# Two-layer trunk with recurrent scans, windowed attention and an MLP

A Trainium2 kernel in Tile, and a series of changes to it. Each change is traced through the code, then its result is given.

The kernel keeps features on partitions and 768 tokens (256 context, 512 latent) on the free dimension. Projections split weights and activations into a high and a low F32R part and add three matmuls per 128-row slice in PSUM, one accumulator for each token segment. Layer 0 builds a chunked recurrence for two directions: `triangles` and `inverse` prepare 32 by 32 inverses, and `prepare`, `step` and `outputs` walk blocks of 64 tokens while the state passes through PSUM. `modulation` is a generator that `project` advances, so its loads and matmuls lie between projections. Tile pools with tags and `bufs` counts give out the SBUF and PSUM slots, and Tile derives the semaphores that order the engines.

## The inputs

The reference program's inputs, by name, type and shape:

~~~text
x: float32 [1, 512, 1024]
c: float32 [1, 1024]
ctx: float32 [1, 256, 1024]
c_ctx: float32 [1024]
w_mod: float32 [2, 1024, 6144]
b_mod: float32 [2, 6144]
norm_mix: float32 [2, 1024]
norm_mlp: float32 [2, 1024]
w_out: float32 [2, 1024, 1024]
mlp_w1: float32 [2, 1024, 4096]
mlp_w2: float32 [2, 4096, 1024]
final_norm: float32 [1024]
ab_w_in: float32 [1, 1024, 2688]
a_q_norm: float32 [1, 64]
a_k_norm: float32 [1, 64]
b_mu_prev: float32 [1, 1920]
b_mu_next: float32 [1, 1920]
b_w0: float32 [1, 2, 512]
b_w2: float32 [1, 2, 64, 512]
b_a0: float32 [1, 2, 512]
b_a2: float32 [1, 2, 64, 512]
b_g2: float32 [1, 128, 512]
b_k_k: float32 [1, 512]
b_k_a: float32 [1, 512]
b_r_k: float32 [1, 8, 64]
b_ln_w: float32 [1, 512]
b_ln_b: float32 [1, 512]
cd_w_in: float32 [1, 1024, 2320]
c_sink: float32 [1, 8]
d_conv_w: float32 [1, 5, 1024]
d_conv_b: float32 [1, 1024]
d_dt_bias: float32 [1, 2, 8]
d_A_log: float32 [1, 2, 8]
d_D: float32 [1, 8]
d_norm_w: float32 [1, 512]
~~~

## The kernel

This version passes the check below. Parts that the changes do not touch are left out, as marked.

~~~python
import math
from contextlib import ExitStack
import numpy as np
import concourse.bass as bass
import concourse.tile as tile
from concourse import mybir
from concourse._compat import with_exitstack
F32 = mybir.dt.float32
F32R = mybir.dt.float32r
AF = mybir.ActivationFunctionType
ALU = mybir.AluOpType
AX = mybir.AxisListType
PSUM = bass.MemoryType.PSUM
DRAM = bass.MemoryType.DRAM
P = 128
D = 1024
KT = 8
NCTX = 256
NLAT = 512
NT = NCTX + NLAT
NTT = NT // P
MLPG = 8
EPS = 1e-6
GN_EPS = 64e-5
DECAY = math.exp(-0.5)
C = 32
NCH = NT // C
NB = NT // 64
WINDOW = 128
CTX_SEG = (0, NCTX, 1)
LAT_SEG = (NCTX, NLAT, 0)
HALVES = (slice(0, 64), slice(64, 128))
TILES = ((0, 1, 2, 3, 4, 5), (1, 0, 5, 4, 3, 2))
BLOCKS = (tuple(range(NB)), (3, 2, 1, 0, 11, 10, 9, 8, 7, 6, 5, 4))
F1_ORDER = ["B0", "B1", "C0", "C1", "x0", "x1", "x2", "x3", "k", "v", "q0", "q1", "q2", "q3"]
CONV_INDEX = {n: i for i, n in enumerate(["x0", "x1", "x2", "x3", "B0", "B1", "C0", "C1"])}
F_ORDER = ["wd", "ad", "gd"] + [f"{n}{p}" for p in range(4) for n in "krv"]
F_INDEX = {n: i for i, n in enumerate(
    ["r0", "r1", "r2", "r3", "k0", "k1", "k2", "k3", "v0", "v1", "v2", "v3", "wd", "ad", "gd"])}
class Cols:
    def __init__(self):
        self.at, self.parts, self.n = {}, [], 0
    def add(self, name, a):
        a = np.asarray(a)
        a = a.reshape(P, -1)
        self.at[name] = (self.n, a.shape[1])
        self.parts.append(a)
        self.n += a.shape[1]
    def array(self):
        return np.ascontiguousarray(np.concatenate(self.parts, axis=1))
def feat(a):
    a = np.asarray(a)
    a = a.reshape(a.shape[:-1] + (a.shape[-1] // P, P))
    return np.moveaxis(a, -1, 0).reshape(P, -1)
def constants():
# ... lines 56 to 74 left out
    s = p % 32
    t = np.arange(32)
    head, slot = p // 64, (p // 32) % 2
    own = (head[:, None] == np.arange(2)[None, :])[:, :, None]
    for dr in (0, 1):
        isk = slot == dr
        sgn = np.where(isk, 1.0, -1.0).astype(f)
        if dr == 0:
            inc, exc = t[None, :] >= s[:, None], t[None, :] > s[:, None]
        else:
            inc, exc = t[None, :] <= s[:, None], t[None, :] < s[:, None]
        c.add(f"rmask{dr}", (own * inc[:, None, :] * sgn[:, None, None]).astype(f))
        c.add(f"kmask{dr}", (own * (exc & isk[:, None])[:, None, :]).astype(f))
        c.add(f"sgn{dr}", sgn)
# ... lines 89 to 118 left out
    def rows(a):
        return np.broadcast_to(np.asarray(a).reshape(1, -1), (P, np.asarray(a).size))
# ... lines 121 to 125 left out
QPERM = np.concatenate([np.concatenate([np.arange(64) + 64 * h, np.arange(64) + 64 * (h + 4)]) for h in range(4)])
YPERM = np.arange(512).reshape(2, 2, 2, 64).transpose(0, 2, 1, 3).reshape(-1)
def tiles_k(w):
    k, n = w.shape
    return np.ascontiguousarray(w.reshape(k // P, P, n // P, P).transpose(2, 1, 0, 3).reshape(n // P, P, k))
def pack(i):
# ... lines 132 to 151 left out
    o["windt"] = np.ascontiguousarray(w[:, 2304:].reshape(KT, P, 16).transpose(1, 0, 2).reshape(P, KT * 16))
    rows = [np.concatenate([QPERM, 512 + n]) for n in (YPERM, np.arange(512))]
    o["wout"] = np.stack([tiles_k(i["w_out"][l][rows[l]]) for l in range(2)])
    o["w1"] = np.stack([tiles_k(i["mlp_w1"][l]) for l in range(2)])
    w2 = i["mlp_w2"].reshape(2, MLPG, 4, P, 4, 2, P)
    o["w2"] = np.ascontiguousarray(w2.transpose(0, 1, 4, 3, 5, 2, 6).reshape(2, MLPG, 4, P, 1024))
    return o
INVS = 'GVV'
FILL = '[[],[q_[3]],[q_[2]],[aqk,avv,q_[0],q_[1]]]'
AMODS = [1,2]
BMODS = []
MODS = [1]*30
@with_exitstack
def tile_trunk(ctx: ExitStack, tc: tile.TileContext, t: dict, out, cc: Cols, pc: Cols):
    nc = tc.nc
    V, A, G, T = nc.vector, nc.scalar, nc.gpsimd, nc.tensor
    def pool(name, bufs=1, space=bass.MemoryType.SB, stack=ctx, side="left"):
        waits = "pool" if space == DRAM else "tile"
        return stack.enter_context(tc.tile_pool(name=name, bufs=bufs, space=space, side=side, reuse_waits=waits))
    uid = [0]
    def u(s):
        uid[0] += 1
        return f"{s}_{uid[0]}"
# ... lines 175 to 177 left out
    cst = cp.tile([P, cc.n], F32, name="cst")
    par = cp.tile([P, pc.n], F32, name="par")
    nc.sync.dma_start(par, t["par"])
    nc.scalar.dma_start(cst[:, 0:256], t["const"][:, 0:256])
    def K(name, a=0, n=None):
        s, w = cc.at[name]
        return cst[:, s + a:s + (w if n is None else a + n)]
    def Q(name, a=0, n=None):
        s, w = pc.at[name]
        return par[:, s + a:s + (w if n is None else a + n)]
    ident, ones = K("ident"), K("ones")
    banks = {}
    def psum_pool(stack, side="left", **tags):
        for tag, v in tags.items():
            banks[tag] = v if isinstance(v, str) else (pool(u(f"ps_{tag}"), 1, PSUM, stack, side),) + v + (tag,)
    def psum(tag, name):
        if isinstance(banks[tag], str):
            tag = banks[tag]
        v = banks[tag]
        if isinstance(v, list):
            v.append(v.pop(0))
            v = v[0]
        p, bufs, n, tag = v
        return p.tile([P, 512 * n], F32, tag=tag, name=u(name), bufs=bufs)
    def split(hi, lo, src, lo_eng=None):
        A.activation(out=hi, in_=src, func=AF.Copy)
        (lo_eng or V).tensor_tensor(out=lo, in0=src, in1=hi.bitcast(F32), op=ALU.subtract)
    def weight(src, n=1024, pool=None):
        raw = wp.tile([P, 1024], F32, tag="wraw", name=u("wraw"), bufs=3)[:, 0:n]
        nc.sync.dma_start(raw, src)
        hi = (pool or wp).tile([P, 1024], F32R, tag="whi", name=u("whi"), bufs=3 if pool else 2)[:, 0:n]
        lo = (pool or wp).tile([P, 1024], F32R, tag="wlo", name=u("wlo"), bufs=3 if pool else 2)[:, 0:n]
        split(hi, lo, raw)
        return hi, lo
    SEGS = (CTX_SEG, LAT_SEG)
    def cols2(seg):
        return slice(256 + seg[0], 256 + seg[0] + seg[1])
    class Split:
        def __init__(self, tags, name):
            self.parts = {s[0]: psum(tag, name)[:, 0:s[1]] for tag, s in zip(tags, SEGS)}
        def __call__(self, s):
            return self.parts[s[0]]
    def part(ps, s):
        return ps(s) if isinstance(ps, Split) else ps[:, cols2(s)]
    def tokens(s):
        return slice(s[0], s[0] + s[1])
    def product(items, xh, xl, ks, segs, first=True, last=True, k0=0):
        n = len(ks)
        for sg in segs:
            for j, k in enumerate(ks):
                for ps, (wh, wl), w0 in items:
                    c = slice(w0 + 128 * (k0 + j), w0 + 128 * (k0 + j + 1))
                    for q, (a, b) in enumerate(((wh, xh), (wh, xl), (wl, xh))):
                        for s in sg:
                            T.matmul(part(ps, s), lhsT=a[:, c], rhs=b[:, k, s[0]:s[0] + s[1]],
                                     start=first and j == 0 and q == 0, stop=last and j == n - 1 and q == 2)
    def sigmoid(out, in_, tmp, halfbias=None):
        A.activation(out=tmp, in_=in_, func=AF.Tanh, scale=0.5, **({} if halfbias is None else {"bias": halfbias}))
        V.tensor_scalar(out=out, in0=tmp, scalar1=1.0, scalar2=0.5, op0=ALU.add, op1=ALU.mult)
    mhalf = cp.tile([P, 48], F32, name="mhalf")
    V.memset(mhalf, -0.5)
    def rsqrt(out, in_, scale, eps, n):
        V.tensor_scalar(out=out, in0=in_, scalar1=scale, scalar2=eps, op0=ALU.mult, op1=ALU.add)
        G.tensor_tensor(out=out, in0=out, in1=mhalf[:, 0:n], op=ALU.pow)
    modp = pool("mod")
    modT = modp.tile([P, 2, 48, 2], F32, name="modT")
    cs = modp.tile([P, KT, 32], F32, name="cs")
    V.memset(cs, 0.0)
    csg = modp.tile([P, KT * 2], F32, name="csg")
# ... lines 247 to 249 left out
    def modulation(l, j, small=None, tags=("mod", "s")):
        ps = psum(tags[0], "mod")
        for k in range(KT):
            for n in range(2):
                if small is None:
                    wm = wp.tile([P, 1024], F32, tag="wraw", name=u("wmod"), bufs=3)
                    nc.sync.dma_start(wm, t["wmod"][3 * l + j - 1, k, n])
                for m in range(2):
                    r, c = 64 * n + 32 * m, slice(512 * m, 512 * m + 512)
                    if small is not None:
                        half = small.tile([P, 512], F32, tag="wm", name=u("wmod"), bufs=2)
# ... lines 261 to 264 left out
        if small is None:
            rows = wp.tile([P, 1024], F32, tag="wraw", name=u("mrows"), bufs=3)[:, 0:512]
        else:
            rows = small.tile([P, 512], F32, tag="wm", name=u("mrows"), bufs=2)
# ... lines 269 to 277 left out
    def first_modulation(q, np_):
        ps = psum("mod", "mod")
        for kp in range(KT // 2):
            wm = np_.tile([P, 1024], F32, tag="wm", name=u("wmod"), bufs=6)
# ... lines 282 to 287 left out
        rows = np_.tile([P, P], F32, tag="mrows", name=u("mrows"), bufs=2)
# ... lines 289 to 296 left out
    def steps(*gens):
        for g in gens:
            for _ in g:
                yield
    def advance(gen):
        next(gen, None)
    def norm_scale(l, which, wname, a=None, k=0, n=KT):
        if a is None:
            a = modp.tile([P, KT, 2], F32, name=u("nscale"))
        V.scalar_tensor_tensor(out=a[:, k:k + n], in0=modT[:, l, 8 * which + k:8 * which + k + n, :], scalar=1.0,
                               in1=Q(wname, 8 * l + k, n).unsqueeze(2).to_broadcast([P, n, 2]),
                               op0=ALU.add, op1=ALU.mult)
        return a
    def mod(l, which, k, v):
        return modT[:, l, 8 * which + k, v:v + 1]
    onesr = cp.tile([P, P], F32R, name="onesr")
    V.tensor_copy(out=onesr, in_=ones)
    def add_squares(np_, acc, x, k, s, eng=G):
        ts = slice(s[0], s[0] + s[1])
        if k == 0:
            A.activation(out=acc[:, ts], in_=x[:, k, ts], func=AF.Square)
            return
        sq = np_.tile([P, NT], F32, tag="nsq", name=u("nsq"), bufs=2)
        A.activation(out=sq[:, ts], in_=x[:, k, ts], func=AF.Square)
        (V if k == KT - 1 else eng).tensor_tensor(out=acc[:, ts], in0=acc[:, ts], in1=sq[:, ts], op=ALU.add)
    def rms_rows(np_, acc, s, tag):
# ... lines 323 to 326 left out
        r = np_.tile([P, 4], F32, tag="nr", name=u("nr"))[:, 0:n]
        rsqrt(r, pr[:, 0:2 * n:2], 1.0 / D, EPS, n)
        rr = [np_.tile([P, 4], F32R, tag=f"nr{j}", name=u("nrs"))[:, 0:n] for j in (0, 1)]
        split(rr[0], rr[1], r)
        dg = np_.tile([P, 2, 4, P], F32R, tag="ndiag", name=u("ndiag"))
# ... lines 332 to 338 left out
    def norm_tile(np_, x, bc, a, l, shift, hh, hl, s, k, eng):
        ts = slice(s[0], s[0] + s[1])
        y = np_.tile([P, NT], F32, tag="ny", name=u("ny"), bufs=2)[:, ts]
        V.scalar_tensor_tensor(out=y, in0=x[:, k, ts], scalar=a[:, k, s[2]:s[2] + 1], in1=bc, op0=ALU.mult, op1=ALU.mult)
        A.activation(out=hh[:, k, ts], in_=y, func=AF.Identity, bias=mod(l, shift, k, s[2]))
        if eng is V:
            V.scalar_tensor_tensor(out=hl[:, k, ts], in0=y, scalar=mod(l, shift, k, s[2]),
                                   in1=hh[:, k, ts].bitcast(F32), op0=ALU.add, op1=ALU.subtract)
        else:
            G.tensor_scalar(out=y, in0=y, scalar1=mod(l, shift, k, s[2]), scalar2=None, op0=ALU.add)
            G.tensor_tensor(out=hl[:, k, ts], in0=y, in1=hh[:, k, ts].bitcast(F32), op=ALU.subtract)
    def norm_mod(np_, x, acc, a, l, shift, hh, hl, s, tag):
        bc = rms_rows(np_, acc, s, tag)
        for k in range(KT):
            norm_tile(np_, x, bc, a, l, shift, hh, hl, s, k, G if s[2] else V)
    s0 = ctx.enter_context(ExitStack())
    qD = dr.tile([5, P, NT], F32, name="qD")
    vaD = dr.tile([P, NTT, P], F32, name="vaD")
    arD = [dr.tile([NTT, P, 4, 256], F32, name=f"arD{d}") for d in (0, 1)]
    kbD = [dr.tile([NTT, P, 4, 256], F32, name=f"kbD{d}") for d in (0, 1)]
    vD = dr.tile([NT, 2, 4, 64], F32, name="vD")
    g1D = dr.tile([4, P, NT], F32, name="g1D")
    g2D = dr.tile([4, P, NT], F32, name="g2D")
    oD = dr.tile([KT, P, NT], F32, name="oD")
    ttD = dr.tile([3, P, 1024], F32, name="ttD")
    rwp = pool("rwkv", stack=s0)
    DD = [rwp.tile([P, 4, NCH], F32, name=f"DD{d}") for d in (0, 1)]
    sq8 = rwp.tile([P, NTT, 8], F32, name="sq8")
    with ExitStack() as sa:
        psum_pool(sa, w=(3, 1), l=(3, 1), s=(1, 1), mod=(1, 1))
        hp_ = pool("h", stack=sa, side="right")
        hh = hp_.tile([P, KT, NT], F32R, name="hh")
        hl = hp_.tile([P, KT, NT], F32R, name="hl")
        muc = rwp.tile([P, 15], F32, name="muc")
        V.tensor_tensor(out=muc, in0=Q("mup"), in1=Q("mun"), op=ALU.add)
        V.tensor_scalar(out=muc, in0=muc, scalar1=-1.0, scalar2=1.0, op0=ALU.mult, op1=ALU.add)
        with ExitStack() as sx:
            xp = pool("x0", stack=sx)
            x0 = xp.tile([P, KT, NT], F32, name="x0")
            with tc.high_priority():
                for k in range(KT):
                    (nc.sync if k % 2 else nc.scalar).dma_start(x0[:, k, :], t["x"][:, k * NT:(k + 1) * NT])
                acc = xp.tile([P, NT], F32, name="acc0")
# ... lines 382 to 384 left out
                rb = xp.tile([P, NT], F32, name="rb")
                for s, tag in zip(SEGS, ("s", "l")):
                    A.activation(out=rb[:, s[0]:s[0] + s[1]], in_=rms_rows(xp, acc, s, tag), func=AF.Copy)
            a0 = modp.tile([P, KT, 2], F32, name="nscale")
            items = []
            for q in range(4):
                with tc.high_priority():
                    first_modulation(q, xp)
                    norm_scale(0, 1, "nmix", a0, 2 * q, 2)
                    for k in (2 * q, 2 * q + 1):
                        for s in SEGS:
                            norm_tile(xp, x0, rb[:, s[0]:s[0] + s[1]], a0, 0, 0, hh, hl, s, k, V)
                if q == 0:
                    items = [(Split(("ww", "wl", "ll")[n], "win"), weight(t["win0"][n], pool=xp), 0) for n in range(3)]
                for it in [items] if q < 3 else [[i] for i in items]:
                    product(it, hh, hl, range(2 * q, 2 * q + 2), [(s,) for s in SEGS], q == 0, q == 3, 2 * q)
                if q == 2:
                    nc.sync.dma_start(cst[:, 256:cc.n], t["const"][:, 256:cc.n])
            lead = [i[0] for i in items]
        ap = pool("a", stack=sa)
        aq = pool("a_last", stack=sa)
        lor = ap.tile([P, 3, 512], F32, name="lor")
        nc.scalar.dma_start(lor, t["lora"].rearrange("a p n -> p a n"))
        LORA = {"w2": lor[:, 0], "a2": lor[:, 1], "g2": lor[:, 2]}
        scan = ap.tile([P, 256], F32, name="scan")
        G.memset(scan, 1.0)
        G.memset(scan[:, ::C], 0.0)
        wah = ap.tile([P, 2, 8], F32, name="wah")
        for n, nm in enumerate(("w0", "a0")):
            V.tensor_scalar(out=wah[:, n], in0=Q(nm), scalar1=0.5, scalar2=None, op0=ALU.mult)
        kac = ap.tile([P, 4], F32, name="kac")
        V.tensor_scalar(out=kac, in0=Q("ka"), scalar1=-1.0, scalar2=1.0, op0=ALU.mult, op1=ALU.add)
        def project(*ns):
            items = [(Split("ww", "win"), weight(t["win0"][n]), 0) for n in ns]
            product(items, hh, hl, range(KT), (SEGS,) if len(ns) == 1 else [(s,) for s in SEGS])
            for _ in ns:
                for _ in range(MODS[ns[0]]):
                    advance(mods)
            return items[0][0] if len(ns) == 1 else [i[0] for i in items]
        mods = steps(*(modulation(0, j) for j in AMODS))
        def shifted(n, name, bufs=2, ps=None, copy=False):
            if ps is None:
                ps = project(n)
            i = F_INDEX[F_ORDER[n]]
            f = ap.tile([P, NT], F32, tag=name, name=u(name), bufs=bufs)
            for s in SEGS:
                ts, src = tokens(s), ps(s)
                if copy:
                    src = temp("raw")[:, ts]
                    A.activation(out=src, in_=ps(s), func=AF.Copy)
                y = f[:, ts]
                A.activation(out=y, in_=src, func=AF.Identity, scale=muc[:, i:i + 1])
                for o, r, m in ((slice(1, s[1]), slice(0, s[1] - 1), "mup"), (slice(0, s[1] - 1), slice(1, s[1]), "mun")):
                    V.scalar_tensor_tensor(out=y[:, o], in0=src[:, r], scalar=Q(m, i, 1), in1=y[:, o], op0=ALU.mult, op1=ALU.add)
            return f
        def tile_of(ps, i):
            s = SEGS[i >= NCTX // P]
            return ps(s)[:, P * i - s[0]:P * i - s[0] + P]
        def token_sums(ps, c, sq):
            for i in range(NTT):
                T.matmul(ps[:, c + 2 * i:c + 2 * i + 2], lhsT=sq[:, P * i:P * i + P], rhs=K("blk2"), start=True, stop=True)
        def token_broadcast(r, name):
            e = temp("tbc").rearrange("p (i h e) -> p i h e", i=NTT, h=2)
            V.tensor_copy(out=e, in_=r.rearrange("p (i h) -> p i h", h=2).unsqueeze(3).to_broadcast([P, NTT, 2, 64]))
            ps = Split("ll", name)
            for i in range(NTT):
                T.matmul(tile_of(ps, i), lhsT=e[:, i, :, :].rearrange("p h e -> p (h e)"), rhs=ident, start=True, stop=True)
            return ps
        def temp(name):
            return aq.tile([P, NT], F32, tag="temp", name=u(name), bufs=3)
# ... lines 455 to 462 left out
        def lora(wname, d, p, src):
            ps = Split("ll", "lora")
            r = slice(64 * d, 64 * d + 64)
            for s in SEGS:
                T.matmul(ps(s), lhsT=LORA[wname][r, P * p:P * p + P], rhs=src[r, s[0]:s[0] + s[1]], start=True, stop=True)
            return ps
        def ch(x):
            return x.rearrange("p (c t) -> p c t", t=C)
        ks, kks, rs_, vs = {}, {}, {}, {}
        def load_k(p):
# ... lines 473 to 477 left out
            kr = aq.tile([P, 12], F32, tag="kr", name=u("kr"), bufs=2)
            rsqrt(kr, kps[:, 0:12], 1.0, 1e-12, 12)
            kk = ap.tile([P, NT], F32, tag="kk", name=u("kk"), bufs=2)
# ... lines 481 to 485 left out
        def load_r(p):
            rs_[p] = shifted(4 + 3 * p, "fr", 2)
        def load_v(p):
            v = vs[p] = shifted(5 + 3 * p, "fv", 2)
            vt = temp("vt").rearrange("p (i c) -> p i c", c=P)
            pv = Split("ll", "vt")
            for i in range(NTT):
                T.transpose(tile_of(pv, i), v[:, P * i:P * i + P], ident)
            for s in SEGS:
                A.activation(out=vt.rearrange("p i c -> p (i c)")[:, tokens(s)], in_=pv(s), func=AF.Copy)
            for h in (0, 1):
                nc.sync.dma_start(vD[:, h, p, :].rearrange("(i q) e -> q i e", q=P), vt[:, :, 64 * h:64 * h + 64])
        def body(p, d, kd, mats):
            k, kk, r = ks[p], kks[p], rs_[p]
            sg = ap.tile([P, NT], F32, tag="sg", name=u("sg"), bufs=2)
# ... lines 501 to 504 left out
            a = ap.tile([P, NT], F32, tag="aa", name=u("aa"), bufs=2)
# ... lines 506 to 509 left out
            kd_ = ap.tile([P, NT], F32, tag="kd", name=u("kd"), bufs=2)
# ... lines 511 to 516 left out
            e = ap.tile([P, NCH, C + 1], F32, tag="e", name=u("e"), bufs=2)
            ei = ap.tile([P, NCH, C + 1], F32, tag="ei", name=u("ei"), bufs=1)
# ... lines 519 to 523 left out
            ar = ap.tile([P, NCH, 2, C], F32, tag="ar", name=u("ar"), bufs=2)
            kb = ap.tile([P, NCH, 2, C], F32, tag="kb", name=u("kb"), bufs=2)
# ... lines 526 to 539 left out
        def tail(p, kd):
# ... lines 541 to 543 left out
            rkb = ap.tile([P, P], F32, tag="rkb", name=u("rkb"), bufs=1)
            V.tensor_scalar(out=rkb, in0=K("blk"), scalar1=Q("rk", p, 1), scalar2=None, op0=ALU.mult)
            pb = Split("ll", "bonus")
            for s in SEGS:
                T.matmul(pb(s), lhsT=rkb, rhs=kd[0][:, tokens(s)], start=True, stop=True)
            g1, g2 = temp("g1"), temp("g2")
            for s in SEGS:
                V.tensor_tensor(out=g2[:, tokens(s)], in0=v[:, tokens(s)], in1=pb(s), op=ALU.mult)
            pg = Split("ll", "gate")
            for s in SEGS:
                T.matmul(pg(s), lhsT=LORA["g2"][:, P * p:P * p + P], rhs=gd[:, tokens(s)], start=True, stop=True)
            for s in SEGS:
                y = g2[:, tokens(s)]
                V.scalar_tensor_tensor(out=y, in0=y, scalar=Q("lnb", p, 1), in1=pg(s), op0=ALU.add, op1=ALU.mult)
                A.activation(out=g1[:, tokens(s)], in_=pg(s), func=AF.Copy, scale=Q("lnw", p, 1))
            for dst, g in ((g1D, g1), (g2D, g2)):
                for h in (0, 1):
                    nc.sync.dma_start(dst[2 * (p // 2) + h, HALVES[p % 2]], g[HALVES[h]])
        INV = [eval(q) for q in INVS]
        def inverse(g, eng):
            m = aq.tile([P, 32, 32], F32, tag="im", name=u("im"), bufs=1)
            V.transpose(m.rearrange("p a b -> p (a b)"), abm[g])
            n = abm[g]
            G.memset(n, 0.0)
            G.memset(n.rearrange("p a b -> p (a b)")[:, ::33], 1.0)
            tmp = aq.tile([P, 256], F32, tag="it", name=u("it"), bufs=1)
            for s in range(31):
                rows, w = 31 - s, s + 1
                tm = tmp[:, 0:rows * w].rearrange("p (a b) -> p a b", b=w)
                eng.tensor_tensor(out=tm, in0=m[:, s + 1:32, s:s + 1].to_broadcast([P, rows, w]),
                                in1=n[:, s:s + 1, 0:w].to_broadcast([P, rows, w]), op=ALU.mult)
                eng.tensor_tensor(out=n[:, s + 1:32, 0:w], in0=n[:, s + 1:32, 0:w], in1=tm, op=ALU.subtract)
            V.transpose(m[0:64].rearrange("p a b -> p (a b)"), n[0:64].rearrange("p a b -> p (a b)"))
            V.transpose(m[64:128].rearrange("p a b -> p (a b)"), n[64:128].rearrange("p a b -> p b a"))
            nc.sync.dma_start(ttD[g], m.rearrange("p a b -> p (a b)"))
        def triangles(p, mats):
            ps = Split("ll", "ab")
            psv = [ps(s).rearrange("q (c y) -> q c y", y=C) for s in SEGS]
            n0 = NCTX // C
            for d, ar, kb in mats:
                for c in range(NCH):
                    for h in (0, 1):
                        rows = slice(64 * h, 64 * h + 64)
                        q = 2 * d + h
                        l, r = (kb[rows, c, 1, :], ar[rows, c, 1, :]) if d == 0 else (ar[rows, c, 1, :], kb[rows, c, 0, :])
                        T.matmul(psv[c >= n0][32 * q:32 * q + 32, c - (n0 if c >= n0 else 0), :], lhsT=l, rhs=r,
                                 start=True, stop=True, tile_position=(64 * h, 32 * q))
            c0 = 0
            while c0 < NCH:
                g, at = divmod(NCH * p + c0, 32)
                n = min(32 - at, (n0 if c0 < n0 else NCH) - c0)
                if at == 0:
                    abm[g] = aq.tile([P, 32, 32], F32, tag="abm", name=u("abm"), bufs=2)
                b = c0 - (n0 if c0 >= n0 else 0)
                V.tensor_tensor(out=abm[g][:, :, at:at + n], in0=psv[c0 >= n0][:, b:b + n, :].rearrange("q c y -> q y c"),
                                in1=K("abmask").unsqueeze(2).to_broadcast([P, 32, n]), op=ALU.mult)
                c0 += n
            for g in range(NCH * p // 32, NCH * (p + 1) // 32):
                with tc.high_priority(-400 if g < 2 else None):
                    inverse(g, INV[g])
        def attention_qk(n, nm, j):
            ps = project(n)
            dst = aq.tile([P, NT], F32, tag="qf", name=u("qf"), bufs=1)
# ... lines 607 to 612 left out
            rr = aq.tile([P, 12], F32, tag="kr", name=u("rr"), bufs=2)
# ... lines 614 to 628 left out
        def attention_v():
# ... lines 630 to 633 left out
            pv = Split("ll", "vtok")
            for i in range(NTT):
                T.transpose(tile_of(pv, i), vraw[:, P * i:P * i + P], ident)
            vt = temp("vtok")
            for s in SEGS:
                A.activation(out=vt[:, tokens(s)], in_=pv(s), func=AF.Copy)
            nc.scalar.dma_start(vaD.rearrange("p i c -> p (i c)"), vt)
        def attention_q(j):
            return lambda: attention_qk(17 + j, "qn", j)
# ... lines 643 to 664 left out
    with ExitStack() as sb:
# ... lines 666 to 669 left out
        kh = tp.tile([P, 2, NT], F32R, name="kh")
        kl = tp.tile([P, 2, NT], F32R, name="kl")
        vtok = tp.tile([P, NTT, P], F32, name="vtok")
        nc.sync.dma_start(vtok, vaD)
        for g in (0, 1):
            kraw = wp.tile([P, 1024], F32R, tag="whi", name=u("kraw"), bufs=2)[:, 0:NT].bitcast(F32)
            for o in HALVES:
                nc.sync.dma_start(kraw[o], qD[4][HALVES[g]])
            split(kh[:, g], kl[:, g], kraw)
        kbd = [bq.tile([P, 4, 2, P], F32, name=f"kbd{n}") for n in range(3)]
        ari = [bq.tile([P, 4, 2, P], F32, name=f"ari{n}") for n in range(3)]
        vms = [[bq.tile([P, 2, 4, 64], F32, name=f"vm{d}{n}") for n in range(2)] for d in (0, 1)]
# ... lines 682 to 684 left out
        ard = [bp.tile([P, 4, 2, 2, 64], F32, name=f"ard{n}") for n in range(5)]
        for n in range(3):
            G.memset(kbd[n], 0.0)
            V.tensor_tensor(out=ari[n].rearrange("p a c n -> p (a c) n")[:, :, 64:128], in0=ident[:, 0:64].unsqueeze(1).to_broadcast([P, 8, 64]),
                            in1=ident[:, 64:128].unsqueeze(1).to_broadcast([P, 8, 64]), op=ALU.add)
        for n in range(5):
            G.memset(ard[n], 0.0)
        tt = bp.tile([P, 3, 32, 32], F32, name="tt")
        for g in range(3):
            nc.sync.dma_start(tt[:, g].rearrange("p a b -> p (a b)"), ttD[g])
        dds = bp.tile([P, 2 * NB, 2, 4], F32, name="dds")
        dsel = bp.tile([P, NB, 2, 4, 2], F32, name="dsel")
        G.tensor_copy(out=dds[:, 0:23, 0, :], in_=DD[0][:, :, 0:23].rearrange("p a n -> p n a"))
        G.tensor_copy(out=dds[:, 0:7, 1, :], in_=DD[1][:, :, 6::-1].rearrange("p a n -> p n a"))
        G.tensor_copy(out=dds[:, 7:23, 1, :], in_=DD[1][:, :, 23:7:-1].rearrange("p a n -> p n a"))
        G.memset(dsel, 1.0)
        for d in (0, 1):
            G.tensor_copy(out=dsel[:, 1:NB, d, :, d], in_=dds[:, 1:2 * NB - 1:2, d, :])
            G.tensor_copy(out=dsel[:, :, d, :, 1 - d], in_=dds[:, 0:2 * NB:2, d, :])
        yacc = bp.tile([P, NTT, 2, 4, 64], F32, name="yacc")
        seen = set()
        turn = [0]
        def prepare(b):
            blk = [BLOCKS[d][b] for d in (0, 1)]
            vm = [vms[d][b % 2] for d in (0, 1)]
            ars, zs, xvs = [], [], []
            ld = []
            for d in (0, 1):
                n = turn[0]
                turn[0] += 1
                i, c = blk[d] // 2, P * (blk[d] % 2)
                kb, ar, bd = kbd[n % 3], ari[n % 3], ard[n % 5]
                nc.sync.dma_start(ar[:, :, :, 0:64], arD[d][i][:, :, c:c + P].rearrange("q a (c n) -> q a c n", c=2))
                for h in (0, 1):
                    r = HALVES[h]
                    nc.sync.dma_start(kb[r, :, :, 64 * h:64 * h + 64], kbD[d][i, r, :, c:c + P].rearrange("q a (c n) -> q a c n", c=2))
                    v = vD[64 * blk[d]:64 * blk[d] + 64, h].rearrange("(j q) a e -> q j (a e)", j=2)
                    for j in (0, 1):
                        s = 32 * (2 * h + d)
                        nc.sync.dma_start(vm[d][s:s + 32, j].rearrange("q a e -> q (a e)"), v[:, 1 - j if d else j, :])
                ld.append((kb, ar))
                ars.append(bd)
                zs.append(bp.tile([P, 4, 2, P], F32, tag="z", name=u("z"), bufs=4))
            def run():
                zks = {}
                for d in (0, 1):
                    kb, ar = ld[d]
                    for h in (0, 1):
                        r = HALVES[h]
                        G.tensor_tensor(out=ars[d][r, :, :, :, 32 * h:32 * h + 32].rearrange("p a c s t -> p (a c) s t"),
                                        in0=ar[r, :, :, 0:64].rearrange("p a c (s t) -> p (a c) s t", s=2),
                                        in1=dsel[r, b, d].rearrange("p a c -> p (a c)").unsqueeze(2).unsqueeze(3).to_broadcast([64, 8, 2, 32]),
                                        op=ALU.mult)
                    for m in (0, 1):
                        ps = psum("zy", "z")
                        for a in (0, 1):
                            for c in (0, 1):
                                T.matmul(ps[:, P * (2 * a + c):P * (2 * a + c) + P], lhsT=kb[:, 2 * m + a, c, :], rhs=ar[:, 2 * m + a, c, :],
                                         start=True, stop=True)
                        pv = ps.rearrange("p (n x) -> p n x", x=P)
                        z = zs[d][:, 2 * m:2 * m + 2].rearrange("p a c x -> p (a c) x")
                        zk = bq.tile([P, 4, 64], F32, tag="zk", name=u("zk"), bufs=4)
                        for dst, c0, nm in ((zk, 32, "kmask"), (z[:, :, 0:64], 0, "rmask")):
                            V.tensor_tensor(out=dst.rearrange("p n (h t) -> p n h t", h=2),
                                            in0=pv[:, :, c0:c0 + 32].unsqueeze(2).to_broadcast([P, 4, 2, 32]),
                                            in1=K(f"{nm}{d}").rearrange("p (h t) -> p h t", h=2).unsqueeze(1).to_broadcast([P, 4, 2, 32]), op=ALU.mult)
                        A.activation(out=z[:, :, 64:128], in_=pv[:, :, 64:128], func=AF.Copy, scale=K(f"sgn{d}"))
                        zks[d, m] = zk
                        yield
                for j in (0, 1):
# ... lines 755 to 760 left out
                    xv = bq.tile([P, 256], F32, tag="xv", name=u("xv"), bufs=4)
# ... lines 762 to 765 left out
        def step(state, n, win, j):
            blk, ars, zs, xvs = win
            cl = (j, 1 - j)
            if state is not None and n < 2 * NB - 1:
                old = bp.tile([P, 2, 4, 64], F32, tag="old", name=u("old"), bufs=1)
# ... lines 771 to 775 left out
            if state is not None:
# ... lines 777 to 781 left out
                xs = bp.tile([P, 256], F32, tag="xs", name=u("xs"), bufs=1)
# ... lines 783 to 786 left out
            for a, d, h in hd:
                q, w = 2 * d + h, 32 * (2 * h + 1 - d)
                g, k = divmod(NCH * a + idx[d], 32)
                T.matmul(pu[w:w + 32, 64 * a:64 * a + 64], lhsT=tt[32 * q:32 * q + 32, g, :, k], rhs=xs[32 * q:32 * q + 32, 64 * a:64 * a + 64],
                         start=True, stop=True, tile_position=(32 * q, w))
            vu = []
            for d in (0, 1):
                x = bp.tile([P, 4, 64], F32, tag="vu", name=u("vu"), bufs=4)
                V.scalar_tensor_tensor(out=x.rearrange("p a e -> p (a e)"), in0=pu[:, 0:256], scalar=K(f"umask{d}"),
                                       in1=vm[d], op0=ALU.mult, op1=ALU.add)
                vu.append(x)
            if n == 2 * NB - 1:
                return vu, None
            pd = psum("ch", "s")
            for h in (0, 1):
                for d in (0, 1):
                    for a in range(4):
                        r = HALVES[h]
                        T.matmul(pd[r, 256 * d + 64 * a:256 * d + 64 * a + 64], lhsT=zs[d][r, a, cl[d], 64:128], rhs=vu[d][r, a, :],
                                 start=True, stop=True, tile_position=(64 * h, 64 * h))
            new = bp.tile([P, 2, 4, 64], F32, tag="state", name=u("state"), bufs=3)
            flat = new.rearrange("p d a e -> p (d a e)")
            if state is None:
                A.activation(out=flat, in_=pd, func=AF.Copy)
            else:
                V.tensor_tensor(out=flat, in0=pd, in1=old.rearrange("p d a e -> p (d a e)"), op=ALU.add)
            return vu, new
        def outputs(state, win, j, vu):
            blk, ars, zs, _ = win
            py = psum("zy", "y")
# ... lines 817 to 832 left out
        def gates(tiles):
            ggs = []
            for i in tiles:
                gg = bp.tile([P, 1024], F32, tag="gg", name=u("gg"), bufs=2).rearrange("p (g a n) -> p g a n", g=2, a=4)
# ... lines 837 to 840 left out
        def finish(tiles, ggs):
            n = len(tiles)
            mean = bp.tile([P, 2, 8], F32, tag="mean", name=u("mean"), bufs=1)
            var = bp.tile([P, 2, 8], F32, tag="var", name=u("var"), bufs=1)
            for j, i in enumerate(tiles):
# ... lines 846 to 849 left out
                sq = bp.tile([P, 8, 64], F32, tag="ysq", name=u("ysq"), bufs=1)
# ... lines 851 to 856 left out
            for j, i in enumerate(tiles):
# ... lines 858 to 865 left out
                o = bp.tile([P, 4, P], F32, tag="oy", name=u("oy"), bufs=2)
# ... lines 867 to 873 left out
        def attend(qi, keys):
# ... lines 875 to 877 left out
            qr = wp.tile([P, 1024], F32R, tag="whi", name=u("qr"), bufs=2).bitcast(F32).rearrange("p (g j c) -> p g j c", g=2, j=4)
# ... lines 879 to 881 left out
            qs = wp.tile([P, 1024], F32R, tag="wlo", name=u("qs"), bufs=2).rearrange("p (g j c) -> p g j c", g=2, j=4)
            A.activation(out=qs, in_=qr, func=AF.Copy)
            V.tensor_tensor(out=qs[64:128], in0=qr[64:128], in1=qs[64:128].bitcast(F32), op=ALU.subtract)
            for g in (0, 1):
                r = HALVES[g]
                prob = []
                for j in range(4):
# ... lines 889 to 894 left out
                    st = tp.tile([P, 4], F32, tag="st", name=u("st"), bufs=6)
# ... lines 896 to 898 left out
                    pr = tp.tile([P, NT], F32, tag="prob", name=u("prob"), bufs=5)
# ... lines 900 to 905 left out
                for kt in range(kt0, kt1):
# ... lines 907 to 909 left out
                    pts = tp.tile([P, 512], F32, tag="pts", name=u("pts"), bufs=2)
# ... lines 911 to 916 left out
            o = tp.tile([P, 4, P], F32, tag="oa", name=u("oa"), bufs=1)
# ... lines 918 to 958 left out
    xl = xlp.tile([P, KT, NLAT], F32, name="xl")
    xc = xlp.tile([P, KT, NCTX], F32, name="xc")
    def hpair(hp):
        return [hp.tile([P, KT, NT], F32R, tag=n, name=u(n)) for n in ("hh", "hl")]
    def dpair(mp, n):
        return [mp.tile([P, 4, NT], F32R, tag=f"d{n % 2}{p}", name=u(f"d{p}")) for p in "hl"]
    class Stream:
        def __getitem__(self, ix):
            p, k, ts = ix
            if ts.start < NCTX:
                assert ts.stop <= NCTX
                return xc[p, k, ts]
            return xl[p, k, slice(ts.start - NCTX, ts.stop - NCTX)]
    x = Stream()
    class Latent:
        def __init__(self, t):
            self.t = t
        def __getitem__(self, ix):
            p, k, ts = ix
            return self.t[p, k, slice(ts.start - NCTX, ts.stop - NCTX)]
    def update(l, which, x, ps, m, segs):
        for s in segs:
            xs = x[:, m, s[0]:s[0] + s[1]]
            V.scalar_tensor_tensor(out=xs, in0=ps[:, cols2(s)], scalar=mod(l, which, m, s[2]), in1=xs, op0=ALU.mult, op1=ALU.add)
    def output_projection(l, x, half, pair, segs, then=None):
        for m in range(KT):
            w = weight(t["wout"][l, m][:, 512 * half:512 * half + 512], 512)
            ps = psum("w", "wout")
            product([(ps, w, 0)], *pair, range(4), (segs,))
            update(l, 2, x, ps, m, segs)
            if then:
                then(m)
    def load_o(mp, pair, half, segs):
        for s in segs:
            ts = slice(s[0], s[0] + s[1])
            for k in range(4):
                o = mp.tile([P, NT], F32, tag="relu", name=u("oload"), bufs=2)[:, 0:s[1]]
                nc.sync.dma_start(o, oD[4 * half + k][:, ts])
                split(pair[0][:, k, ts], pair[1][:, k, ts], o)
    def mlp(mp, md, l, x, segs, hh, hl, parts, square, then, side=iter(())):
        t0, t1 = segs[0][0], segs[-1][0] + segs[-1][1]
        ts = slice(t0, t1)
        for g in range(MLPG):
            dh, dl = dpair(md, g)
            for js in ((0, 1), (2,), (3,)) if g == 0 else ((0,), (1,), (2,), (3,)):
# ... lines 1004 to 1008 left out
                for j, it in zip(js, items):
                    r = mp.tile([P, NT], F32, tag="relu", name=u("relu"), bufs=2)
# ... lines 1011 to 1026 left out
    LATS = ((256, 256, 0), (512, 256, 0))
    hps = ctx.enter_context(ExitStack())
    hp = pool("hpair", stack=hps, side="right")
    with ExitStack() as sc:
# ... lines 1031 to 1037 left out
        acc = mp.tile([P, NT], F32, name="acc")
# ... lines 1039 to 1049 left out
        def to_next(s):
            if not nxt:
                for _ in mods:
                    pass
                nxt.extend((norm_scale(1, 1, "nmix"), *hpair(hp)))
            norm_mod(mp, x, acc, nxt[0], 1, 0, *nxt[1:], s, "s" if s[0] == 0 else "mod")
        mlp(mp, md, 0, x, SEGS, hh, hl, SEGS, lambda m, s: add_squares(mp, acc, x, m, s), to_next, mods)
        hh, hl = nxt[1:]
    LAT = (LAT_SEG,)
# ... lines 1059 to 1062 left out
    with ExitStack() as sh:
        psum_pool(sh, w=(2, 2), l="pt", s="pt")
        sp = pool("l1", stack=sh)
        def temp(name):
            return sp.tile([P, NT], F32, tag="temp", name=u(name), bufs=3)
        def project(segs, *ns):
            items = [(psum("w", "win"), weight(t["win1"][n]), 0) for n in ns]
            product(items, hh, hl, range(KT), (segs,) if len(ns) == 1 else [(s,) for s in segs])
            return [i[0] for i in items]
        cw = sp.tile([P, 48], F32, name="cw")
# ... lines 1073 to 1089 left out
        def to_tokens(src, dst, tag="l"):
            for j, m in ((0, 512), (512, 256)) if tag == "l" else ((0, NT),):
                o = 0 if tag == "l" else 256
                ps = psum(tag, "tok")
                for c in range(0, m, P):
                    T.transpose(ps[:, o + c:o + c + P], src[:, j + c:j + c + P], ident)
                A.activation(out=dst[:, j // P:(j + m) // P], in_=ps[:, o:o + m].rearrange("p (i c) -> p i c", c=P), func=AF.Copy)
        q1 = kp.tile([P, 2, 4, NLAT], F32R, name="q1")
        k1h = kp.tile([P, 2, NT], F32R, name="k1h")
        k1l = kp.tile([P, 2, NT], F32R, name="k1l")
        vt1 = kp.tile([P, NTT, P], F32, name="vt1")
# ... lines 1101 to 1128 left out
        dtw = sp.tile([P, KT * 16], F32, name="dtw")
        nc.sync.dma_start(dtw, t["windt"])
        dwh = sp.tile([P, KT * 16], F32R, name="dwh")
        dwl = sp.tile([P, KT * 16], F32R, name="dwl")
# ... lines 1133 to 1145 left out
        def small(name):
            return kp.tile(N6, F32, name=name)
        def rows6(name):
            return Q(name).unsqueeze(1).to_broadcast(N6)
# ... lines 1150 to 1162 left out
        am = sp.tile([P, 16], F32, name="am")
# ... lines 1164 to 1180 left out
        def attend1(qi):
# ... lines 1182 to 1185 left out
            for g in (0, 1):
                r = slice(64 * g, 64 * g + 64)
                prob = []
                for j in range(4):
# ... lines 1190 to 1199 left out
                    st = tp.tile([P, 6], F32, tag="st", name=u("st"), bufs=6)
# ... lines 1201 to 1204 left out
                    pr = tp.tile([P, NT], F32, tag="prob", name=u("prob"), bufs=5)
# ... lines 1206 to 1213 left out
                for m, kt in enumerate(kts):
# ... lines 1215 to 1217 left out
                    pts = tp.tile([P, 512], F32, tag="pts", name=u("pts"), bufs=2)
# ... lines 1219 to 1229 left out
        def go(n):
            for _ in range(n):
                advance(attention)
# ... lines 1233 to 1247 left out
        Bf = kp.tile([P, 2, NT], F32, name="Bf")
        Cf = kp.tile([P, 2, NLAT], F32, name="Cf")
        Bt = kp.tile([P, NTT, 2, P], F32, name="Bt")
        xt = kp.tile([P, NTT, 4, P], F32, name="xt")
# ... lines 1252 to 1265 left out
    with ExitStack() as si:
# ... lines 1267 to 1270 left out
        neg = sp.tile([P, 2, P], F32R, name="neg")
        unit = sp.tile([P, P], F32R, name="unit")
# ... lines 1273 to 1275 left out
        def states():
            for d in (0, 1):
                h = None
                for n, i in enumerate(TILES[d]):
# ... lines 1280 to 1282 left out
                    xw = sp.tile([P, 8, 64], F32, tag="xw", name=u("xw"), bufs=2)
# ... lines 1284 to 1288 left out
                    new = sp.tile([P, 8, 64], F32, tag=f"hs{d}{n}", name=u("hs"), bufs=1)
# ... lines 1290 to 1296 left out
        def own(i):
# ... lines 1298 to 1301 left out
            cb = sp.tile([P, 2, P], F32, tag="cb", name=u("cb"), bufs=2)
# ... lines 1303 to 1305 left out
            for d in (0, 1):
                x_ = sp.tile([P, 8, 64], F32, tag="xd", name=u("xd"), bufs=3)
                V.tensor_tensor(out=x_, in0=xh, in1=dt[:, i, 8 * d:8 * d + 8].unsqueeze(2).to_broadcast([P, 8, 64]), op=ALU.mult)
                xd.append(x_)
            y = ys[i] = sp.tile([P, 512], F32, tag="y", name=u("y"), bufs=2)
            G.tensor_tensor(out=y.rearrange("p (h e) -> p h e", e=64), in0=xh, in1=Q("dskip").unsqueeze(2).to_broadcast([P, 8, 64]), op=ALU.mult)
            py = psum("yd", "yd")
            for g in (0, 1):
                for d in (0, 1):
                    pr = psum("ss", "seg")
                    e = sp.tile([P, 4, P], F32, tag="seg", name=u("seg"), bufs=3)
# ... lines 1317 to 1332 left out
        def rest(i):
            ts = slice(P * (i - 2), P * (i - 2) + P)
            y = ys[i]
            for d in (0, 1):
# ... lines 1337 to 1339 left out
                yo = sp.tile([P, 8, 64], F32, tag="yo", name=u("yo"), bufs=2)
# ... lines 1341 to 1344 left out
            ss = sp.tile([P, 2], F32, tag="ss", name=u("ss"), bufs=2)
            for g in (0, 1):
                sq = sp.tile([P, 256], F32, tag="gsq", name=u("gsq"), bufs=1)
# ... lines 1348 to 1355 left out
            o = sp.tile([P, 4, P], F32, tag="oa", name=u("oy"), bufs=2)
# ... lines 1357 to 1361 left out
        def beside(a, b, n):
            for _ in a:
                for _ in range(n):
                    advance(b)
                yield
# ... lines 1367 to 1384 left out
    with ExitStack() as se:
# ... lines 1386 to 1390 left out
        acc = mp.tile([P, NT], F32, name="acc1")
# ... lines 1392 to 1397 left out
        def to_out(s):
            ts = slice(s[0] - NCTX, s[0] - NCTX + s[1])
            bc = rms_rows(mp, acc, s, "s" if s[0] == NCTX else "mod")
            for k in range(KT):
                V.scalar_tensor_tensor(out=xl[:, k, ts], in0=xl[:, k, ts], scalar=Q("fin", k, 1), in1=bc, op0=ALU.mult, op1=ALU.mult)
                nc.sync.dma_start(out[:, k, ts], xl[:, k, ts])
        mlp(mp, md, 1, x, LAT, hh, hl, LATS, lambda m, s: add_squares(mp, acc, x, m, s), to_out)
_INS = ("x", "const", "par", "lora", "wmod", "wmod0", "win0", "win1", "winz", "windt", "wout", "w1", "w2")
def kernel(**inputs):
# ... lines 1407 to 1411 left out
    for name in _INS:
        a = packed[name]
        arrays[f"in_{name}_dram"] = a
        t[name] = nc.dram_tensor(f"in_{name}_dram", a.shape, mybir.dt.from_np(a.dtype), kind="ExternalInput").ap()
    out = nc.dram_tensor("out_0_dram", (P, KT, NLAT), F32, kind="ExternalOutput").ap()
# ... lines 1417 to 1422 left out
~~~

## The check

Each version is built for the chip and then run in the instruction-level simulator with its race detector on. The run must end, and the outputs must be finite and agree with the reference within bounds. A version can fail by a data race (a PSUM bank conflict among them), a semaphore race, a deadlock, NaN or inf, wrong values, a read of memory that it has not written, or a refusal by the build. The simulator fills memory that was never written with NaN and refuses most reads of bytes that still belong to an earlier tile. Tile gives a tile its slot at its first write; tiles of one tag take their slots in the order in which the code first writes them, while other ready work may be reordered; a deadlock over slots is found when the kernel is built.

## Change 1, to the kernel above

~~~diff
--- before.py
+++ after.py
@@ -213,8 +213,8 @@
     def cols2(seg):
         return slice(256 + seg[0], 256 + seg[0] + seg[1])
     class Split:
-        def __init__(self, tags, name):
-            self.parts = {s[0]: psum(tag, name)[:, 0:s[1]] for tag, s in zip(tags, SEGS)}
+        def __init__(self, tag, name):
+            self.parts = {s[0]: psum(tag, name)[:, 0:s[1]] for s in SEGS}
         def __call__(self, s):
             return self.parts[s[0]]
     def part(ps, s):
@@ -395,7 +395,7 @@
                         for s in SEGS:
                             norm_tile(xp, x0, rb[:, s[0]:s[0] + s[1]], a0, 0, 0, hh, hl, s, k, V)
                 if q == 0:
-                    items = [(Split(("ww", "wl", "ll")[n], "win"), weight(t["win0"][n], pool=xp), 0) for n in range(3)]
+                    items = [(Split("l" if n == 2 else "w", "win"), weight(t["win0"][n], pool=xp), 0) for n in range(3)]
                 for it in [items] if q < 3 else [[i] for i in items]:
                     product(it, hh, hl, range(2 * q, 2 * q + 2), [(s,) for s in SEGS], q == 0, q == 3, 2 * q)
                 if q == 2:
@@ -415,7 +415,7 @@
         kac = ap.tile([P, 4], F32, name="kac")
         V.tensor_scalar(out=kac, in0=Q("ka"), scalar1=-1.0, scalar2=1.0, op0=ALU.mult, op1=ALU.add)
         def project(*ns):
-            items = [(Split("ww", "win"), weight(t["win0"][n]), 0) for n in ns]
+            items = [(Split("w", "win"), weight(t["win0"][n]), 0) for n in ns]
             product(items, hh, hl, range(KT), (SEGS,) if len(ns) == 1 else [(s,) for s in SEGS])
             for _ in ns:
                 for _ in range(MODS[ns[0]]):
@@ -446,7 +446,7 @@
         def token_broadcast(r, name):
             e = temp("tbc").rearrange("p (i h e) -> p i h e", i=NTT, h=2)
             V.tensor_copy(out=e, in_=r.rearrange("p (i h) -> p i h", h=2).unsqueeze(3).to_broadcast([P, NTT, 2, 64]))
-            ps = Split("ll", name)
+            ps = Split("l", name)
             for i in range(NTT):
                 T.matmul(tile_of(ps, i), lhsT=e[:, i, :, :].rearrange("p h e -> p (h e)"), rhs=ident, start=True, stop=True)
             return ps
@@ -461,7 +461,7 @@
         sigmoid(gd, gd, gd)
         abm = [None] * 3
         def lora(wname, d, p, src):
-            ps = Split("ll", "lora")
+            ps = Split("l", "lora")
             r = slice(64 * d, 64 * d + 64)
             for s in SEGS:
                 T.matmul(ps(s), lhsT=LORA[wname][r, P * p:P * p + P], rhs=src[r, s[0]:s[0] + s[1]], start=True, stop=True)
@@ -488,7 +488,7 @@
         def load_v(p):
             v = vs[p] = shifted(5 + 3 * p, "fv", 2)
             vt = temp("vt").rearrange("p (i c) -> p i c", c=P)
-            pv = Split("ll", "vt")
+            pv = Split("l", "vt")
             for i in range(NTT):
                 T.transpose(tile_of(pv, i), v[:, P * i:P * i + P], ident)
             for s in SEGS:
@@ -543,13 +543,13 @@
             V.tensor_tensor(out=kd[0], in0=kd[0], in1=r, op=ALU.mult)
             rkb = ap.tile([P, P], F32, tag="rkb", name=u("rkb"), bufs=1)
             V.tensor_scalar(out=rkb, in0=K("blk"), scalar1=Q("rk", p, 1), scalar2=None, op0=ALU.mult)
-            pb = Split("ll", "bonus")
+            pb = Split("l", "bonus")
             for s in SEGS:
                 T.matmul(pb(s), lhsT=rkb, rhs=kd[0][:, tokens(s)], start=True, stop=True)
             g1, g2 = temp("g1"), temp("g2")
             for s in SEGS:
                 V.tensor_tensor(out=g2[:, tokens(s)], in0=v[:, tokens(s)], in1=pb(s), op=ALU.mult)
-            pg = Split("ll", "gate")
+            pg = Split("l", "gate")
             for s in SEGS:
                 T.matmul(pg(s), lhsT=LORA["g2"][:, P * p:P * p + P], rhs=gd[:, tokens(s)], start=True, stop=True)
             for s in SEGS:
@@ -577,7 +577,7 @@
             V.transpose(m[64:128].rearrange("p a b -> p (a b)"), n[64:128].rearrange("p a b -> p b a"))
             nc.sync.dma_start(ttD[g], m.rearrange("p a b -> p (a b)"))
         def triangles(p, mats):
-            ps = Split("ll", "ab")
+            ps = Split("l", "ab")
             psv = [ps(s).rearrange("q (c y) -> q c y", y=C) for s in SEGS]
             n0 = NCTX // C
             for d, ar, kb in mats:
@@ -631,7 +631,7 @@
             vraw = temp("vraw")
             for s in SEGS:
                 A.activation(out=vraw[:, tokens(s)], in_=ps(s), func=AF.Copy)
-            pv = Split("ll", "vtok")
+            pv = Split("l", "vtok")
             for i in range(NTT):
                 T.transpose(tile_of(pv, i), vraw[:, P * i:P * i + P], ident)
             vt = temp("vtok")
~~~

The change gives `Split` one PSUM tag for both segments in place of one tag per segment, and rewrites its callers to match. Two things are to be checked: whether the tiles that the first three `items` hold open together fit the slots of tags `w` and `l`, and whether every `Split` call passes a tag that is a key of `banks`.

`psum_pool(sa, w=(3, 1), l=(3, 1), s=(1, 1), mod=(1, 1))` gives `w` and `l` three one-bank slots each. At `q == 0` each item takes two tiles of one tag, so items 0 and 1 ask for four of `w` and item 2 for two of `l`. `product` has the segment loop outermost: the context tiles of items 0 and 1 are written first, then the latent tile of item 0. The latent tile of item 1 is the fourth.

All stay open until `q == 3`, and `lead` hands them on after the loop. `shifted`, which takes such a tile as `ps`, writes into `ap` or `aq`, pools opened on the side and bytes that `xp` gives up. `xp` still holds item 1's `whi` and `wlo` (`pool=xp`) for the matmuls into the fourth tile. That tile waits for a slot, the slot for a reader, the reader for `xp`, and `xp` for that tile. Later `project` calls queue behind it in `w` and keep both `whi` slots of `wp`.

The nine printed `Split` calls pass `"w"` or `"l"`, both keys of `banks`. The circle over `w` remains.

Verdict: it deadlocks.

Result: the version deadlocked.

~~~text
DeadlockException: Deadlock detected!
Tile win_48_285 (needed by I-321, InstMatmult from kernel.py::232) is waiting for a slot of tag 'w' of pool 'ps_w_1' (bufs=3); all of that tag's slots are held by win_42_276, win_43_277, win_47_284.
Tile whi_122_851 (needed by I-853, InstActivation from kernel.py::203) is waiting for a slot of tag 'whi' of pool 'weights' (bufs=2); all of that tag's slots are held by whi_114_780, whi_98_683.
Tile wmod_175_1260 (needed by I-1261, InstDMACopy from kernel.py::256) is waiting for a slot of tag 'wraw' of pool 'weights' (bufs=3); all of that tag's slots are held by wraw_121_849, wraw_143_971, wraw_172_1206.
If the tiles on a line above must be live at the same time, raise bufs= for their tag or give some of them another tag.
  line 1417, in kernel: with tile.TileContext(nc, schedule_with_timeline_sim=True) as tc:
~~~

## Change 2, to the kernel above

~~~diff
--- before.py
+++ after.py
@@ -156,11 +156,11 @@
     w2 = i["mlp_w2"].reshape(2, MLPG, 4, P, 4, 2, P)
     o["w2"] = np.ascontiguousarray(w2.transpose(0, 1, 4, 3, 5, 2, 6).reshape(2, MLPG, 4, P, 1024))
     return o
-INVS = 'GVV'
-FILL = '[[],[q_[3]],[q_[2]],[aqk,avv,q_[0],q_[1]]]'
 AMODS = [1,2]
 BMODS = []
+INVS = 'VGV'
 MODS = [1]*30
+FILL = '[[],[q_[3]],[q_[2]],[aqk,avv,q_[0],q_[1]]]'
 @with_exitstack
 def tile_trunk(ctx: ExitStack, tc: tile.TileContext, t: dict, out, cc: Cols, pc: Cols):
     nc = tc.nc
@@ -403,10 +403,12 @@
             lead = [i[0] for i in items]
         ap = pool("a", stack=sa)
         aq = pool("a_last", stack=sa)
-        lor = ap.tile([P, 3, 512], F32, name="lor")
-        nc.scalar.dma_start(lor, t["lora"].rearrange("a p n -> p a n"))
-        LORA = {"w2": lor[:, 0], "a2": lor[:, 1], "g2": lor[:, 2]}
-        scan = ap.tile([P, 256], F32, name="scan")
+        lor = aq.tile([P, 1024], F32, tag="lor", name="lor", bufs=1)
+        nc.scalar.dma_start(lor, t["lora"][0:2].rearrange("a p n -> p a n"))
+        g2w = ap.tile([P, 512], F32, name="g2w")
+        nc.scalar.dma_start(g2w, t["lora"][2])
+        LORA = {"w2": lor[:, 0:512], "a2": lor[:, 512:1024], "g2": g2w}
+        scan = aq.tile([P, 256], F32, tag="scan", name="scan", bufs=1)
         G.memset(scan, 1.0)
         G.memset(scan[:, ::C], 0.0)
         wah = ap.tile([P, 2, 8], F32, name="wah")
@@ -561,7 +563,9 @@
                     nc.sync.dma_start(dst[2 * (p // 2) + h, HALVES[p % 2]], g[HALVES[h]])
         INV = [eval(q) for q in INVS]
         def inverse(g, eng):
-            m = aq.tile([P, 32, 32], F32, tag="im", name=u("im"), bufs=1)
+            m, tmp = (aq.tile([P, n], F32, tag=tag, name=u(nm), bufs=1)
+                      for tag, nm, n in zip(("im", "it") if g < 2 else ("lor", "scan"), ("im", "it"), (1024, 256)))
+            m = m.rearrange("p (a b) -> p a b", b=32)
             V.transpose(m.rearrange("p a b -> p (a b)"), abm[g])
             n = abm[g]
             G.memset(n, 0.0)
~~~

The change moves `lor` and `scan` into tagged `a_last` tiles, splits off `g2w`, lets `inverse` ask for those tags when `g` is 2, and sets `INVS` to `'VGV'`. Two things are to be checked: whether every `lora` read of `lor` precedes the first write of `m` in `inverse(2)`, and whether the `tmp` that `inverse` finally uses has a slot free.

`lor` now holds only `w2` and `a2`; `tail` reads `LORA["g2"]` from `g2w` in `ap`. With `NCH` at 24, `triangles` calls `inverse(0)` at p = 1, `inverse(1)` at p = 2 and `inverse(2)` at p = 3, the last with `mats` that hold `ar` and `kb` of p = 3. Tag `lor` has one slot of 4096 bytes, which 1024 F32 fill exactly. The first write of `m`, a `V.transpose`, gets it only when every reader of `lor` is done. Those readers need nothing from `inverse(2)`, whose product goes to `ttD[2]` and is read in `sb`, so the wait ends.

The generator binds `tmp`, but `tmp = aq.tile([P, 256], F32, tag="it", name=u("it"), bufs=1)` rebinds it before the loop. The first tile is never written, so it takes no slot and `scan` keeps its own. The `it` slot passes through g = 0, 1, 2 in code order, each time after 31 steps.

Space balances too: `ap` loses 7168 bytes and gains 2048 for `g2w`, while `a_last` gains 5120.

Verdict: it passes the check.

Result: the version passed the check.

## Change 3, on top of change 2

~~~diff
--- before.py
+++ after.py
@@ -74,9 +74,9 @@
     c.add("sin", (np.sin(ang) * np.where(d % 32 < 16, -1, 1)[:, None]).astype(f))
     s = p % 32
     t = np.arange(32)
-    head, slot = p // 64, (p // 32) % 2
-    own = (head[:, None] == np.arange(2)[None, :])[:, :, None]
+    slot = (p // 32) % 2
     for dr in (0, 1):
+        own = ((p // 64 ^ dr)[:, None] == np.arange(2)[None, :])[:, :, None]
         isk = slot == dr
         sgn = np.where(isk, 1.0, -1.0).astype(f)
         if dr == 0:
@@ -158,9 +158,9 @@
     return o
 AMODS = [1,2]
 BMODS = []
-INVS = 'VGV'
 MODS = [1]*30
 FILL = '[[],[q_[3]],[q_[2]],[aqk,avv,q_[0],q_[1]]]'
+INVS = 'VGV'
 @with_exitstack
 def tile_trunk(ctx: ExitStack, tc: tile.TileContext, t: dict, out, cc: Cols, pc: Cols):
     nc = tc.nc
@@ -570,7 +570,6 @@
             n = abm[g]
             G.memset(n, 0.0)
             G.memset(n.rearrange("p a b -> p (a b)")[:, ::33], 1.0)
-            tmp = aq.tile([P, 256], F32, tag="it", name=u("it"), bufs=1)
             for s in range(31):
                 rows, w = 31 - s, s + 1
                 tm = tmp[:, 0:rows * w].rearrange("p (a b) -> p a b", b=w)
@@ -680,7 +679,7 @@
             for o in HALVES:
                 nc.sync.dma_start(kraw[o], qD[4][HALVES[g]])
             split(kh[:, g], kl[:, g], kraw)
-        kbd = [bq.tile([P, 4, 2, P], F32, name=f"kbd{n}") for n in range(3)]
+        kbd = [bq.tile([P, 4, 2, 64], F32, name=f"kbd{n}") for n in range(3)]
         ari = [bq.tile([P, 4, 2, P], F32, name=f"ari{n}") for n in range(3)]
         vms = [[bq.tile([P, 2, 4, 64], F32, name=f"vm{d}{n}") for n in range(2)] for d in (0, 1)]
         for d in (0, 1):
@@ -688,7 +687,6 @@
                 G.memset(vms[d][n], 0.0)
         ard = [bp.tile([P, 4, 2, 2, 64], F32, name=f"ard{n}") for n in range(5)]
         for n in range(3):
-            G.memset(kbd[n], 0.0)
             V.tensor_tensor(out=ari[n].rearrange("p a c n -> p (a c) n")[:, :, 64:128], in0=ident[:, 0:64].unsqueeze(1).to_broadcast([P, 8, 64]),
                             in1=ident[:, 64:128].unsqueeze(1).to_broadcast([P, 8, 64]), op=ALU.add)
         for n in range(5):
@@ -719,12 +717,11 @@
                 i, c = blk[d] // 2, P * (blk[d] % 2)
                 kb, ar, bd = kbd[n % 3], ari[n % 3], ard[n % 5]
                 nc.sync.dma_start(ar[:, :, :, 0:64], arD[d][i][:, :, c:c + P].rearrange("q a (c n) -> q a c n", c=2))
+                nc.sync.dma_start(kb, kbD[d][i][:, :, c:c + P].rearrange("q a (c n) -> q a c n", c=2))
                 for h in (0, 1):
-                    r = HALVES[h]
-                    nc.sync.dma_start(kb[r, :, :, 64 * h:64 * h + 64], kbD[d][i, r, :, c:c + P].rearrange("q a (c n) -> q a c n", c=2))
                     v = vD[64 * blk[d]:64 * blk[d] + 64, h].rearrange("(j q) a e -> q j (a e)", j=2)
                     for j in (0, 1):
-                        s = 32 * (2 * h + d)
+                        s = 32 * (2 * (h ^ d) + d)
                         nc.sync.dma_start(vm[d][s:s + 32, j].rearrange("q a e -> q (a e)"), v[:, 1 - j if d else j, :])
                 ld.append((kb, ar))
                 ars.append(bd)
@@ -739,13 +736,18 @@
                                         in0=ar[r, :, :, 0:64].rearrange("p a c (s t) -> p (a c) s t", s=2),
                                         in1=dsel[r, b, d].rearrange("p a c -> p (a c)").unsqueeze(2).unsqueeze(3).to_broadcast([64, 8, 2, 32]),
                                         op=ALU.mult)
-                    for m in (0, 1):
-                        ps = psum("zy", "z")
-                        for a in (0, 1):
-                            for c in (0, 1):
-                                T.matmul(ps[:, P * (2 * a + c):P * (2 * a + c) + P], lhsT=kb[:, 2 * m + a, c, :], rhs=ar[:, 2 * m + a, c, :],
-                                         start=True, stop=True)
-                        pv = ps.rearrange("p (n x) -> p n x", x=P)
+                for m in (0, 1):
+                    pz = [psum("zy", "z") for _ in (0, 1)]
+                    for a in (0, 1):
+                        for c in (0, 1):
+                            for d in (0, 1):
+                                kb, ar = ld[d]
+                                for h in (0, 1):
+                                    o = HALVES[h ^ d]
+                                    T.matmul(pz[d][o, P * (2 * a + c):P * (2 * a + c) + P], lhsT=kb[HALVES[h], 2 * m + a, c, :],
+                                             rhs=ar[HALVES[h], 2 * m + a, c, :], start=True, stop=True, tile_position=(64 * h, 64 * (h ^ d)))
+                    for d in (0, 1):
+                        pv = pz[d].rearrange("p (n x) -> p n x", x=P)
                         z = zs[d][:, 2 * m:2 * m + 2].rearrange("p a c x -> p (a c) x")
                         zk = bq.tile([P, 4, 64], F32, tag="zk", name=u("zk"), bufs=4)
                         for dst, c0, nm in ((zk, 32, "kmask"), (z[:, :, 0:64], 0, "rmask")):
@@ -789,7 +791,7 @@
                 xs = xv
             pu = psum("ch", "u")
             for a, d, h in hd:
-                q, w = 2 * d + h, 32 * (2 * h + 1 - d)
+                q, w = 2 * d + h, 32 * (2 * (h ^ d) + 1 - d)
                 g, k = divmod(NCH * a + idx[d], 32)
                 T.matmul(pu[w:w + 32, 64 * a:64 * a + 64], lhsT=tt[32 * q:32 * q + 32, g, :, k], rhs=xs[32 * q:32 * q + 32, 64 * a:64 * a + 64],
                          start=True, stop=True, tile_position=(32 * q, w))
~~~

The change packs `kbd` without zero blocks, swaps the head halves of direction 1 in `z`, `vm` and `pu`, and drops the second `tmp` in `inverse`. Two things are to be checked: whether `scan` has had its last read when `tmp` takes its slot, and whether each half of the state from `pd` holds the head that `ars` has in that half.

For g = 2 the `tmp` of `inverse` is now the tile of tag `scan`, which has `bufs=1` and 256 F32, the size of `scan`. Its first write waits until every reader of `scan` has finished. `inverse(2)` feeds only `ttD[2]`, which is loaded into `tt` in `sb`, so no reader of `scan` waits on it. This place holds.

`pz[d][o, ...]` with `o = HALVES[h ^ d]` puts head h of direction 1 into half 1 - h of `z`. `vm` at `32 * (2 * (h ^ d) + d)` and `pu` at `32 * (2 * (h ^ d) + 1 - d)` do the same, so `vu[1]` is swapped as well. The `pd` matmul still reads and writes the same `HALVES[h]`, with `tile_position=(64 * h, 64 * h)`. Half h of the direction 1 state therefore holds head 1 - h.

`ars[d][r, ...]` is still built from `ar[r, ...]`, so half h of `ars[1]` holds head h. `dds` likewise takes the rows of `DD[1]` unswapped. Direction 1 pairs each head's factors with the other head's state, and the output is wrong.

Verdict: it gives wrong values.

Result: the version gave wrong values.

~~~text
output 0 (1, 512, 1024): relative error 3.380e-01 (under 2e-2 is asked for); farthest at (0, 219, 98): 4.096965312957764 for -1.1823196411132812
~~~

## Change 4, to the kernel above

~~~diff
--- before.py
+++ after.py
@@ -160,7 +160,7 @@
 FILL = '[[],[q_[3]],[q_[2]],[aqk,avv,q_[0],q_[1]]]'
 AMODS = [1,2]
 BMODS = []
-MODS = [1]*30
+MODS = [0]*6+[1]*4+[2]*11
 @with_exitstack
 def tile_trunk(ctx: ExitStack, tc: tile.TileContext, t: dict, out, cc: Cols, pc: Cols):
     nc = tc.nc
~~~

The change replaces the uniform `MODS` list with 21 entries that advance `mods` not at all at low projection indices and twice at high ones. Two things are to be checked: whether `MODS` has an entry for every first index that `project` receives, and whether `modulation` for each `j` in `AMODS` is complete before `modT` is read for it.

The new list has 6 + 4 + 11 = 21 entries, indices 0 to 20, and `project` reads `MODS[ns[0]]`. The first three names of `F_ORDER` come from `lead`, so projections start at index 3. `load_v` reaches 5 + 3·3 = 14, and `attention_q(j)` passes `17 + j`, at most 20. Every index has an entry.

`mods` runs `modulation(0, 1)` and then `modulation(0, 2)`. Over projections 3 to 20 the uniform list gives 18 advances, and the kernel above passes with them. The new list gives 0 for 3 to 5, 4 for 6 to 9 and 22 for 10 to 20, so 26. `advance` is `next(gen, None)`, so a call on a finished generator does nothing, and when `sa` closes `mods` is at least as far as before. Inside `sa` the printed reads of `modT` are `which` 0 and 1, columns 0 to 15, made by `first_modulation`. Later columns are read by `update`, in `output_projection`, after `sa` has closed.

Two advances in a row put more `wraw` tiles between projections. A slot comes back after the reads of its own tile, `split` for a `raw` tile, matmuls for a `wm` tile and transposes for a `rows` tile, and none of these needs a later `wraw` tile, so no circle arises.

Verdict: it passes the check.

Result: the version passed the check.
